# A change to a kernel

A Trainium2 kernel in raw Bass. Each change is traced through the code before it is run; then its result is given, and at the end why.

## The inputs

From the reference program:

~~~python
D_MODEL = 1024
BATCH = 1
SEQ = 512
DEPTH = 1
F32 = jnp.float32
EPS = 1e-6
MEM_LEN = 256
GRID_W = 64
CONV_W = 3
ML_HEADS = 4
ML_HEAD_DIM = 128
ML_WIDTH = ML_HEADS * ML_HEAD_DIM
ML_CHUNK = 64
NA_HEADS = 8
NA_HEAD_DIM = 64
NA_WIDTH = NA_HEADS * NA_HEAD_DIM
NA_WIN_ROWS_MAX = 8
NA_WIN_COLS = 16
XA_HEADS = 4
XA_HEAD_DIM = 128
XA_WIDTH = XA_HEADS * XA_HEAD_DIM
N_BRANCHES = 3
D_FF = 2816
IN_SPLITS = (ML_WIDTH, ML_WIDTH, ML_WIDTH, ML_WIDTH, 4 * ML_HEADS, 3 * NA_WIDTH, XA_WIDTH, N_BRANCHES * D_MODEL)
IN_WIDTH = sum(IN_SPLITS)
NEG_INIT = -1e30
DEPTH_2 = 2
N_A = DEPTH_2 // 2
N_B = DEPTH_2 - N_A
N_HEADS = 16
HEAD_DIM = D_MODEL // N_HEADS
Q_BLOCK = 128
_drawn_inputs = setup_inputs
def setup_inputs(seed=0):
    out = dict(first_inputs(seed))
    for name, value in second_inputs(seed + 1).items():
        if name != "x":
            out[name + "_2"] = value
    return out
def setup_inputs(seed=0):
    import zlib
    import numpy as np
    out = dict(_drawn_inputs(seed))
    spreads = {}
    factors = {'b_ml_igate': 8.0,
     'b_ml_conv': 7.156,
     'ml_norm_g': 2.826,
     'na_rpb': 5.397,
     'mem_norm_g': 8.0,
     'b_merge_gate': 8.0,
     'b_ffn_conv': 4.186,
     'attn_norm_2': 3.394,
     'ffn_norm_2': 5.395,
     'kv_norm_2': 28.728,
     'k_norm_2': 32.707,
     'q_norm_2': 27.253}
    for name, (base, spread) in spreads.items():
        noise = np.random.default_rng([zlib.crc32(name.encode()), seed]).standard_normal(out[name].shape)
        drawn = base * np.exp(spread * noise) if base else spread * noise
        out[name] = __import__('jax').numpy.asarray(drawn.astype(out[name].dtype))
    for name, factor in factors.items():
        out[name] = (out[name] * factor).astype(out[name].dtype)
    return out
~~~

## The kernel

This version passes the check below. Parts that the changes do not touch are left out, as marked.

~~~python
import numpy as np
import concourse.bass as bass
from concourse import mybir
F32 = mybir.dt.float32
F32R = mybir.dt.float32r
ALU = mybir.AluOpType
ACT = mybir.ActivationFunctionType
AX = mybir.AxisListType
P = 128
D = 1024
KB = D // P
S = 512
TB = S // P
M = 256
MB = M // P
F = 2816
FB = F // P
NSLOT = 4
LO_PARTS = 4
UW = KB * P
EPS = 1e-6
NEG = -1e30
ML_H, XA_H, FA_PAIRS, NA_PAIRS = 4, 4, 8, 4
ROWS, GRID = 8, 64
QC, KC = P // ROWS, M // ROWS
KEY0 = (0, 64, 192, 256)
# ... lines 27 to 32 stand in the diff
         ("bf", 1), ("kn", 1), ("qn", 1), ("fc10", FB), ("fc11", FB), ("fc12", FB), ("fc20", FB), ("fc21", FB),
         ("fc22", FB), ("fin", KB)]
COL, NCOL = {}, 0
for _n, _w in _COLS:
    COL[_n] = NCOL
    NCOL += _w
SLOTS = []
for _un in ("naq", "nak", "nav", "xq"):
    SLOTS.append(((_un, 0), None))
_na = [[("naq", _p + 1), ("nak", _p + 1), ("nav", _p + 1), (("xq", 1), ("memk", 0), ("memk", 2))[_p]] for _p in range(3)]
_na.append([("memv", 0), ("gate", 0), ("memv", 2), ("xq", 2)])
for _p, _units in enumerate(_na):
    for _s, _un in enumerate(_units):
        SLOTS.append((_un, ("na", _p, _s)))
# ... lines 47 to 98 left out
    if _prev is not None and _prev[0] in ("memv", "nav", "mlv"):
# ... lines 100 to 113 left out
U, O = {}, {}
_u, _o = NATT, NL1
for _n, _nu, _no in (("merge", len(MRG), len(MRG)), ("out", 8, 8), ("up0", 44, 44), ("down0", 24, 8), ("ain", 24, 24),
                     ("aout", 8, 8), ("up1", 44, 44), ("down1", 24, 8), ("f", 1, 1), ("fv", 8, 0), ("fa", 24, 0)):
    U[_n], O[_n] = _u, _o
# ... lines 119 to 132 left out
_o = O["fa"] + FA_L * FA_PAIRS
for _n, _nu, _no in (("bout", 8, 8), ("up2", 44, 44), ("down2", 24, 8)):
    U[_n], O[_n] = _u, _o
# ... lines 136 to 140 left out
def two_blocks(nc, A, out):
# ... lines 142 to 161 left out
    X = fixed("X", [P, KB, S])
    XH = fixed("XH", [P, KB, S], F32R)
    XL = fixed("XL", [P, KB, S], F32R)
    RAW = fixed("RAW", [P, NSLOT, UW])
    WH = fixed("WH", [P, NSLOT, UW], F32R)
    WL = fixed("WL", [P, NSLOT, UW], F32R)
# ... lines 168 to 227 left out
    FH = at("FH", 0, [P, FB, S], F32R)
    FL = at("FL", 44, [P, FB, S], F32R)
# ... lines 230 to 245 left out
    bank = [nc.alloc_psum_tensor(f"bank{b}", [P, S], F32) for b in range(8)]
    LB = bank[0:2]
    SB = bank[2:4]
    TRB = bank[4:6]
    OB = bank[6:8]
# ... lines 251 to 253 left out
    sem = nc.alloc_semaphore
    raw_full = [sem(f"raw_full{s}") for s in range(NSLOT)]
    hi_ready, lo_ready, unit_done = sem("hi_ready"), sem("lo_ready"), sem("unit_done")
    lin_free = sem("lin_free")
    par_ready = sem("par_ready")
    par_rest = sem("par_rest")
    x_in, par_in, mem_in, consts, masks = [sem(f"x_in{h}") for h in range(4)], sem("par_in"), [sem(f"mem_in{h}") for h in range(2)], sem("consts"), sem("masks")
    sq_ready, split_ready, parted = sem("sq_ready"), sem("split_ready"), sem("parted")
    xh_ready, x_sum = sem("xh_ready"), sem("x_sum")
    fin_sum = sem("fin_sum")
    norm_sum, r_ready = sem("norm_sum"), sem("r_ready")
    epi_done, half_act, v_src, v_ready = sem("epi_done"), sem("half_act"), sem("v_src"), sem("v_ready")
    extra_full = sem("extra_full")
    vn_in = [sem("vn_in0"), sem("vn_in1")]
    s_full, s_read, mx_ready, p_exp, p_ready = (sem(n) for n in ("s_full", "s_read", "mx_ready", "p_exp", "p_ready"))
    t_full, t_out, pv_done, o_free = sem("t_full"), sem("t_out"), sem("pv_done"), sem("o_free")
    bias_in = [sem("bias_in0"), sem("bias_in1")]
    bias_ready = sem("bias_ready")
    gate_dve, gate_act, gates_out, ue_in = sem("gate_dve"), sem("gate_act"), sem("gates_out"), sem("ue_in")
    e_ready, ms_full, ms_read, mp_ready, mpv_done, nd_free = (
        sem(n) for n in ("e_ready", "ms_full", "ms_read", "mp_ready", "mpv_done", "nd_free"))
    h_ready, h_rs, y_arg, y_done = (sem(n) for n in ("h_ready", "h_rs", "y_arg", "y_done"))
    yh_ready, yl_ready = sem("yh_ready"), sem("yl_ready")
    mg_arg, mg_act, mrg, mrg_hi, mrg_lo = (sem(n) for n in ("mg_arg", "mg_act", "mrg", "mrg_hi", "mrg_lo"))
    conv_ready, glu_ready, ff_ready, ffh_ready, ffl_ready = (
        sem(n) for n in ("conv_ready", "glu_ready", "ff_ready", "ffh_ready", "ffl_ready"))
    a_ready, ah_ready, al_ready = sem("a_ready"), sem("ah_ready"), sem("al_ready")
    fgate_dve, fgate_act, fc_out = sem("fgate_dve"), sem("fgate_act"), sem("fc_out")
    cb_in = [sem("cb_in0"), sem("cb_in1")]
    q_raw, q_sq, q_lo, q_sum, q_rs, fg_ready = (
        sem(n) for n in ("q_raw", "q_sq", "q_lo", "q_sum", "q_rs", "fg_ready"))
    col_sum, v_full, f_v, f_g, f_epi = (sem(n) for n in ("col_sum", "v_full", "f_v", "f_g", "f_epi"))
    fs_full, fs_read, fp_exp, fp_ready, ft_full, ft_out, fpv, fo_free, fy = (
        sem(n) for n in ("fs_full", "fs_read", "fp_exp", "fp_ready", "ft_full", "ft_out", "fpv", "fo_free",
# ... lines 288 to 294 stand in the diff
        return slice(2 * (g % 2) + j, 2 * (g % 2) + j + 1)
    def half_of(t, g, j):
        return t[:, j, M * (g % 2):M * (g % 2) + M]
    HBANK = [bank[4][:, 0:3 * (P + 1)].rearrange("p (q e) -> p q e", e=P + 1),
             bank[5][:, 0:3 * (P + 1)].rearrange("p (q e) -> p q e", e=P + 1),
             bank[6][:, 0:2 * (P + 1)].rearrange("p (q e) -> p q e", e=P + 1)]
    def h_place(d, q):
        return (d, q) if q < 3 else (2, d)
    def h_den(d, q):
        return 3 * d + q if q < 3 else 6 + d
    def mixer_bank(o):
        return {LEV[("nav", 0)]: bank[6], LEV[("xq", 0)]: bank[4]}.get(o, LB[o % 2])
    def width(u):
        j = u - U["merge"]
        return UW // 2 if 0 <= j < len(MRG) and MRG[j][0] == "br" else UW
    def blk(t, n):
        return t[:, bass.ds(n, 1), :].rearrange("p o s -> p (o s)")
# ... lines 312 to 315 left out
    def f_bank(p, use):
        return LB[(O["fa"] + FA_L * p + FA_USE[p][use]) % 2]
    BOUT = [bank[7], LB[O["bout"] % 2], LB[(O["bout"] + 1) % 2], bank[2], bank[3], bank[4], bank[5], bank[6]]
    def fa_slots(slot):
        for n in range(FA_SLOTS):
            slot(n // 3, n % 3, fa_step(n))
# ... lines 322 to 324 left out
    def _(sp):
        def load(u0, j, i, per, src, width):
            s = (u0 + j) % NSLOT
            if u0 + j >= NSLOT:
                sp.wait_ge(lo_ready, i * per + (u0 + j - NSLOT + 1))
            sp.dma_start(RAW[:, s, 0:width], src).then_inc(raw_full[s], 16)
        def stream(name, w, iters, per):
            with sp.Fori(0, iters) as i:
                for j in range(per):
                    load(U[name], j, i, per, w[bass.ds(i * per + j, 1), :, :].rearrange("o p n -> p (o n)"), UW)
        def stream_down(name, w):
            with sp.Fori(0, 2) as i:
                for j in range(12):
                    k0 = sum(DOWN_KC[:j % 3]) * P
                    kw = DOWN_KC[j % 3] * P
                    load(U[name], j, i, 12,
                         w[bass.ds(i * 4 + j // 3, 1), :, k0:k0 + kw].rearrange("o p n -> p (o n)"), kw)
        def load_x(n):
            sp.dma_start(X[:, 2 * n:2 * n + 2, :], A["x"][:, 2 * n:2 * n + 2, :]).then_inc(x_in[n], 16)
        for u in range(NATT):
# ... lines 345 to 348 left out
            if u == 3:
                sp.dma_start(PAR[:, FIRST_COLS:NCOL], A["par"][:, FIRST_COLS:NCOL]).then_inc(par_rest, 16)
            if UNITS[u] in BIAS_AFTER:
                p = BIAS_AFTER[UNITS[u]]
                if p >= 2:
                    sp.wait_ge(s_read, 2 * (SIDX[("na", p - 2, 3)] + 1))
                for j in range(2):
                    sp.dma_start(BN[p % 2][j][:, :, :], A["rpb"][p, :, j, :, :]).then_inc(bias_in[p % 2], 16)
            if u == 3:
                for h in range(2):
                    b = slice(h * KB // 2, (h + 1) * KB // 2)
                    sp.dma_start(MEMT[:, b, :], A["mem"][:, b, :]).then_inc(mem_in[h], 16)
            heads = {("mlk", 1): (0, 1), ("mg", 0): (2, 3)}.get(UNITS[u], ())
            if heads:
                if heads[0] == 0:
                    sp.wait_ge(gates_out, 16)
                    sp.wait_ge(o_free, NA_PAIRS)
                for h in heads:
                    for d in range(2):
                        row = gates_d[0, 32 * d + h, :]
                        sp.dma_start(UE[:, h, d, :], row.partition_broadcast(P)).then_inc(ue_in, 16)
# ... lines 370 to 383 left out
        def row_biases(pp):
            if pp == 0:
                sp.wait_ge(fc_out, 16)
            if pp >= 2:
                sp.wait_ge(fs_read, 2 * FA_G * (pp - 1))
            for h in range(2):
                sp.dma_start(CB[:, pp % 2, h, :], fc_d[2 * pp + h, :].partition_broadcast(P))\
                    .then_inc(cb_in[pp % 2], 16)
        for n in range(FA_SLOTS):
            load(U["fa"], n, 0, 0, A["w_fa"][n, :, :], UW)
            if n >= 6 and n % 3 == 0:
                row_biases(n // 3 - 2)
        for n in range(KB):
            load(U["bout"], n, 0, 0, A["w_bout"][n, :, :], UW)
            if n in (0, 3):
# ... lines 399 to 408 stand in the diff
            s = (u0 + j) % NSLOT
            pool.wait_ge(hi_ready, i * per + (u0 + j + 1))
            parts = LO_PARTS * width(u0 + j) // UW
            for c in range(parts):
                w = slice(c * UW // LO_PARTS, (c + 1) * UW // LO_PARTS)
                last = nc.gpsimd.tensor_tensor(WL[:, s, w], RAW[:, s, w], WH[:, s, w].bitcast(F32), ALU.subtract)
            last.then_inc(lo_ready, 1)
        def lo_forget():
            s = U["f"] % NSLOT
            pool.wait_ge(hi_ready, U["f"] + 1)
            raw, w = (t[:, s, :].rearrange("p (k c) -> p k c", c=P) for t in (RAW, WH))
            nc.gpsimd.tensor_tensor(w[:, :, 32:48], raw[:, :, 0:16], w[:, :, 0:16].bitcast(F32), ALU.subtract)\
                .then_inc(lo_ready, 1)
        def los(name, iters, per):
            with pool.Fori(0, iters) as i:
                for j in range(per):
                    lo(U[name], j, i, per)
# ... lines 426 to 472 left out
        def causal(dst, src):
            return nc.gpsimd.affine_select(out=dst, in_=src, compare_op=ALU.is_ge, fill=-NEG, base=0,
                                           pattern=[[0, 2], [-1, P]], channel_multiplier=1)
        def f_masks(pp, g):
# ... lines 477 to 481 left out
            b = slice((3 - g) * P, (4 - g) * P)
# ... lines 483 to 489 left out
        def lo_parted(n):
            s = (U["bout"] + n) % NSLOT
            pool.wait_ge(hi_ready, U["bout"] + n + 1)
            for w in [slice(c * 2 * P, min((c + 1) * 2 * P, KEND)) for c in range(LO_PARTS)]:
                nc.gpsimd.tensor_tensor(WL[:, s, w], RAW[:, s, w], WH[:, s, w].bitcast(F32), ALU.subtract)
            nc.gpsimd.tensor_tensor(WEL[:, n, :], RAW[:, s, KEND:UW], WEH[:, n, :].bitcast(F32), ALU.subtract)\
                .then_inc(lo_ready, 1)
# ... lines 497 to 504 left out
        los("down2", 2, 12)
    @block.scalar
    def _(act):
        A_ = nc.scalar.activation
        def hi(u0, j, i, per):
            if not isinstance(i, int) or u0 + j + i * per < NUNITS:
                s = (u0 + j) % NSLOT
                act.wait_ge(raw_full[s], i * (16 * per // NSLOT) + 16 * ((u0 + j) // NSLOT + 1))
                if u0 + j >= NSLOT:
                    act.wait_ge(unit_done, i * per + (u0 + j - NSLOT + 1))
                w = slice(0, width(u0 + j))
                A_(WH[:, s, w], RAW[:, s, w], ACT.Copy).then_inc(hi_ready, 1)
        AHEAD = 3
        LN_EXP = "natural_log_exp_and_others"
        def split(src, n, name, g, dst, width=S):
# ... lines 520 to 523 left out
            A_(dst, src, ACT.Identity, scale=g).then_inc(sq_ready, 1)
        def rstd(name, dst, width, inv):
# ... lines 526 to 530 left out
            A_(dst, TE[:, 0:width], ACT.Exp, scale=-0.5).then_inc(r_ready, 1)
# ... lines 532 to 534 left out
        def x_hi(n):
            if n % 2 == 0:
                act.wait_ge(x_in[n // 2], 16)
            A_(XH[:, n, :], X[:, n, :], ACT.Identity, scale=col("mix_g", n)).then_inc(xh_ready, 1)
        def x_square(n):
            if n >= 2:
                act.wait_ge(x_sum, n - 1)
            A_((SQ, TE)[n % 2][:], X[:, n, :], ACT.Square).then_inc(sq_ready, 1)
# ... lines 543 to 672 left out
        def residual(name, iters, per, outs, gain, last=False, unrolled=None, have=0):
            def body(i, at_end, after=None):
                for j in range(per):
# ... lines 676 to 679 left out
                    if (j + 1) % (per // outs) == 0:
                        n = j // (per // outs)
                        nn = i * outs + n
                        if not last:
                            act.wait_ge(lin_free, i * outs + (O[name] + n + 3))
                            act.wait_ge(split_ready, i * outs + (SPL[name] + n))
# ... lines 686 to 688 left out
                            A_(SQ[:], blk(X, nn), ACT.Square).then_inc(sq_ready, 1)
# ... lines 690 to 711 left out
        def up(name, l, iters, fn):
            with act.Fori(0, iters) as i:
                for n in range(2):
                    hi(U[name], 2 * n + AHEAD, i, 4)
                    act.wait_ge(conv_ready, i * 2 + (FB * l + n + 1))
                    A_(TD[:], TC[:], fn).then_inc(glu_ready, 1)
                    hi(U[name], 2 * n + 1 + AHEAD, i, 4)
                    act.wait_ge(ff_ready, i * 2 + (FB * l + n + 1))
                    A_(blk(FH, i * 2 + n), TA[:], ACT.Copy).then_inc(ffh_ready, 1)
# ... lines 721 to 723 left out
        with act.Fori(0, 2) as i:
            for n in range(4):
# ... lines 726 to 728 left out
                A_(blk(AH, i * 4 + n), TA[:], ACT.Copy).then_inc(ah_ready, 1)
        residual("aout", 2, 4, 4, "fg1")
        up("up1", 1, 11, ACT.Silu)
        def other_split(n):
            A_(AH[:, n, :], X[:, n, :], ACT.Identity, scale=col("ag1", n)).then_inc(ah_ready, 1)
        def during_down1(j):
            if j in (22, 23):
                act.wait_ge(unit_done, U["down1"] + j)
                for n in range(4) if j == 22 else range(4, KB - 1):
                    other_split(n)
        residual("down1", 2, 12, 4, "kvg", unrolled=during_down1)
# ... lines 740 to 746 left out
        def o_split(n):
            act.wait_ge(fy, n + 1)
            if n == 0:
                act.wait_ge(unit_done, U["fa"] + 3 * FA_LAST + 2)
            A_(AH[:, n, :], FY[:, n, :], ACT.Copy).then_inc(oh_ready, 1)
        def hi_parted(n):
            s = (U["bout"] + n) % NSLOT
            act.wait_ge(raw_full[s], 16 * ((U["bout"] + n) // NSLOT + 1))
            act.wait_ge(unit_done, U["bout"] + n - NSLOT + 1)
            if n == 0:
                act.wait_ge(fc_out, 16)
            A_(WH[:, s, 0:KEND], RAW[:, s, 0:KEND], ACT.Copy)
            A_(WEH[:, n, :], RAW[:, s, KEND:UW], ACT.Copy).then_inc(hi_ready, 1)
        def hi_behind(n):
            s = (U["bout"] + n) % NSLOT
            act.wait_ge(raw_full[s], 16 * ((U["bout"] + n) // NSLOT + 1))
            act.wait_ge(bout_read, n - NSLOT + 1)
            A_(WH[:, s, :], RAW[:, s, :], ACT.Copy).then_inc(hi_ready, 1)
# ... lines 765 to 785 left out
        def exps(pp, g):
            c = FA_G * pp + g
            for j in range(2):
                act.wait_ge(fs_read, 2 * c + j + 1)
                for n, (t, o) in enumerate(FA_PARTS[g]):
                    w, a = slice(o, o + P * (t + 1)), slice(2 * j + n, 2 * j + n + 1)
# ... lines 792 to 800 left out
        def values_out(h):
            for t in range(TB):
                if t < TB - 1:
                    act.wait_ge(v_full, (TB - 1) * h + t + 1)
                else:
                    act.wait_ge(unit_done, U["fv"] + 4 * h + 4)
# ... lines 807 to 818 left out
        def slot(p, s, c):
# ... lines 820 to 846 left out
        fa_slots(slot)
        exps(FA_LAST - 1, 2)
        head_rstd(FA_LAST, 1)
        hi_parted(AHEAD)
        turned(FA_LAST - 1, 2)
        out_gate(FA_LAST)
        o_split(FA_LAST - 1)
        exps(FA_LAST, 0)
        turned(FA_LAST, 0)
        exps(FA_LAST, 1)
        hi_behind(4)
        turned(FA_LAST, 1)
        exps(FA_LAST, 2)
        hi_behind(5)
        turned(FA_LAST, 2)
        hi_behind(6)
        hi_behind(7)
# ... lines 864 to 869 stand in the diff
        def split(src, n, name, g, h, l, width=S, acc=SS):
            c = SPL[name] + n
            dve.wait_ge(sq_ready, c + 1)
            v.tensor_tensor(acc[:, 0:width], acc[:, 0:width], (SQ, TE)[c % 2][:, 0:width], ALU.add)
            v.scalar_tensor_tensor(out=l, in0=src, scalar=g, in1=h.bitcast(F32), op0=ALU.mult,
                                   op1=ALU.subtract).then_inc(split_ready, 1)
        dve.sem_inc(lin_free, 2)
        v.memset(SS[:], 0.0)
        v.memset(TD[:, 0:M], 0.0)
        dve.drain()
        dve.wait_ge(par_in, 16)
        def x_lo(n):
            dve.wait_ge(xh_ready, n + 1)
            v.scalar_tensor_tensor(out=XL[:, n, :], in0=X[:, n, :], scalar=col("mix_g", n),
                                   in1=XH[:, n, :].bitcast(F32), op0=ALU.mult, op1=ALU.subtract)\
                .then_inc(split_ready, 1)
        def x_add(n):
            dve.wait_ge(sq_ready, n + 1)
            v.tensor_tensor(SS[:], SS[:], (SQ, TE)[n % 2][:], ALU.add).then_inc(x_sum, 1)
# ... lines 889 to 908 left out
        def read_lin(ev, out_, in1, scalar=None):
# ... lines 910 to 913 left out
            if scalar is None:
                v.tensor_tensor(out_, in0, in1, ALU.mult).then_inc(lin_free, 1)
            else:
                v.scalar_tensor_tensor(out=out_, in0=in0, scalar=scalar, in1=in1, op0=ALU.mult,
                                       op1=ALU.mult).then_inc(lin_free, 1)
        def conv3(c, taps, n, bias, off):
            mid = 0 - off
            w = [col(x, n) for x in taps]
            if bias is not None:
                v.tensor_scalar(TC[:], c[:], w[mid], col(bias, n), ALU.mult, ALU.add)
# ... lines 924 to 926 left out
            for k in range(3):
                d = k + off
                if d == 0:
                    continue
                dve.drain()
                if d < 0:
                    last = v.scalar_tensor_tensor(out=TC[:, -d:S], in0=c[:, 0:S + d], scalar=w[k],
                                                  in1=TC[:, -d:S], op0=ALU.mult, op1=ALU.add)
                else:
                    last = v.scalar_tensor_tensor(out=TC[:, 0:S - d], in0=c[:, d:S], scalar=w[k],
                                                  in1=TC[:, 0:S - d], op0=ALU.mult, op1=ALU.add)
            return last
        def half_done(kind, n, count):
            dve.wait_ge(y_arg, count)
            v.scalar_tensor_tensor(out=(Q if kind == "mlq" else K)[:, n % 2, :], in0=TA[:], scalar=1.0,
                                   in1=TC[:], op0=ALU.add, op1=ALU.mult)
        def head_out(h):
            dve.wait_ge(mpv_done, 4 * h + 4)
            for n, sl in ((0, slice(0, 3)), (1, slice(3, 6)), (2, slice(6, 8))):
# ... lines 946 to 949 left out
            for n, sl in ((0, slice(0, 3)), (1, slice(3, 6)), (2, slice(6, 8))):
# ... lines 951 to 959 left out
            for q in range(TB):
                b, n = h_place(1, q)
                c = h_den(1, q)
                last = v.scalar_tensor_tensor(out=HQ[:, q, :], in0=HBANK[b][:, n, 0:P], scalar=ND[:, c:c + 1],
                                              in1=HQ[:, q, :], op0=ALU.mult, op1=ALU.add)
# ... lines 965 to 970 left out
        def branch(gates, b, bank_):
            v.scalar_tensor_tensor(out=gates[b], in0=gates[b], scalar=1.0, in1=bank_[:], op0=ALU.add, op1=ALU.mult)\
                .then_inc(lin_free, 1)
            dve.drain()
            if b == 1:
                v.tensor_tensor(gates[0], gates[0], gates[1], ALU.add)
# ... lines 977 to 980 left out
        for t, (un, st) in enumerate(SLOTS):
# ... lines 982 to 984 left out
            if st and st[0] in ("xa", "na"):
# ... lines 986 to 988 left out
                for j in range(2):
# ... lines 990 to 996 left out
                    v.tensor_tensor_reduce(out=half_of(SX, g, j), in0=SB[j][:, 0:M], in1=b, scale=1.0, scalar=NEG,
                                           op0=ALU.add, op1=ALU.max, accum_out=MX[:, turn_of(g, j)])\
# ... lines 999 to 1008 left out
            for pk, pp, ps in done:
                if ps != 3:
                    continue
# ... lines 1012 to 1025 left out
            if st and st[0] == "ml":
# ... lines 1027 to 1032 left out
                b = SB[m % 2]
# ... lines 1034 to 1039 left out
                dg = slice(P * s, P * (s + 1))
# ... lines 1041 to 1047 left out
            if t == GATE_T + 1:
                v.tensor_scalar(GT[:, 0, :], TA[0:64, :], col("gb", 0, slice(0, 64)), None, ALU.add)
                v.tensor_scalar(TA[64:128, :], TA[64:128, :], col("gb", 0, slice(64, 128)), None, ALU.add)
# ... lines 1051 to 1053 left out
            if t == GATE_T + 3:
# ... lines 1055 to 1058 left out
                v.tensor_tensor_scan(GT[0:32, 2, :], TE[0:32, :], GT[0:32, 1, :], 0.0, ALU.mult, ALU.add)
                v.tensor_tensor_scan(GT[32:64, 2, ::-1], TE[32:64, :], GT[32:64, 1, ::-1], 0.0, ALU.mult,
                                     ALU.add)
            if t == GATE_T + 4:
# ... lines 1063 to 1068 left out
                v.tensor_tensor(GU[:, 1, :], GT[:, 2, :], GU[:, 0, :], ALU.add).then_inc(gate_dve, 1)
                dve.drain().then_inc(v_src, 1)
            if un:
                kind, n = un
                dve.wait_ge(unit_done, UIDX[un] + 1)
# ... lines 1074 to 1091 left out
                elif kind in ("mlq", "mlk"):
# ... lines 1093 to 1097 left out
                    if un in LATE_KEYS:
                        continue
# ... lines 1100 to 1109 left out
            for e in EXTRA[t]:
                extras += 1
                dve.wait_ge(extra_full, extras)
                b = LB[LEV[e] % 2]
                if e[0] == "ht":
                    v.scalar_tensor_tensor(out=Y[:, 8 + e[1], :], in0=SO[:, e[1] % 2, :], scalar=1.0, in1=b[:],
                                           op0=ALU.add, op1=ALU.mult).then_inc(lin_free, 1)
                    dve.drain().then_inc(y_done, 1)
                    continue
# ... lines 1119 to 1129 left out
                if kind == "gate":
                    v.tensor_scalar(d, b, -1.0, None, ALU.mult).then_inc(lin_free, 1)
                else:
                    v.tensor_copy(d, b).then_inc(lin_free, 1)
# ... lines 1134 to 1138 left out
        for j, (kind, n, b) in enumerate(MRG):
            gates = [EG[(3 * n + c) % EARLY][:] for c in range(3)]
            bank_ = LB[(O["merge"] + j) % 2]
            dve.wait_ge(unit_done, U["merge"] + j + 1)
            if kind == "mg":
                done += 1
                v.tensor_tensor(TA[:], bank_[:], R[:], ALU.mult).then_inc(lin_free, 1)
                dve.drain().then_inc(mg_arg, 1)
                dve.wait_ge(mg_act, done)
                continue
            branch(gates, b, bank_)
            if b == 2:
                v.tensor_tensor(gates[0], gates[0], gates[2], ALU.add)
                dve.drain()
                v.tensor_scalar(TA[:], gates[0], 0.5, None, ALU.mult).then_inc(mrg, 1)
                dve.wait_ge(mrg_hi, n + 1)
                v.tensor_tensor(GL[n][:], TA[:], GH[n][:].bitcast(F32), ALU.subtract).then_inc(mrg_lo, 1)
                dve.drain()
        def residual(name, iters, per, outs, gain, last=False, unrolled=None, banks=None):
            v.memset(SS[:], 0.0)
            if name == "down0":
                v.memset(TC[:], 0.0)
            dve.drain()
            def body(i):
                for n in range(outs):
# ... lines 1164 to 1171 stand in the diff
                        dve.wait_ge(sq_ready, i * outs + (SPL[name] + n + 1))
                        v.tensor_tensor(SS[:], SS[:], SQ[:], ALU.add)
                        if name == "down0":
                            v.tensor_tensor(TC[:], TC[:], TE[:], ALU.add)
# ... lines 1176 to 1182 stand in the diff
                with dve.Fori(0, iters) as i:
                    body(i)
            if not last:
                if name != "down0":
                    dve.drain()
                    v.tensor_copy(SSH[:], SS[:])
                    dve.drain()
                    v.tensor_tensor(SSL[:], SS[:], SSH[:].bitcast(F32), ALU.subtract).then_inc(parted, 1)
                dve.wait_ge(r_ready, NORM[name] + 1)
        def up(name, l, iters, off, taps, bias):
            with dve.Fori(0, iters) as i:
                for n in range(2):
                    nn = i * 2 + n
                    dve.wait_ge(unit_done, i * 4 + (U[name] + 2 * n + 1))
                    v.tensor_tensor(TA[:], LB[0 if (O[name] % 2) == 0 else 1][:], R[:], ALU.mult)\
                        .then_inc(lin_free, 1)
                    dve.drain()
                    conv3(TA, taps, nn, bias, off).then_inc(conv_ready, 1)
                    dve.wait_ge(unit_done, i * 4 + (U[name] + 2 * n + 2))
                    v.tensor_tensor(TE[:], LB[1 if (O[name] % 2) == 0 else 0][:], R[:], ALU.mult)\
                        .then_inc(lin_free, 1)
                    dve.drain()
                    dve.wait_ge(glu_ready, i * 2 + (FB * l + n + 1))
                    v.tensor_tensor(TA[:], TE[:], TD[:], ALU.mult).then_inc(ff_ready, 1)
                    dve.wait_ge(ffh_ready, i * 2 + (FB * l + n + 1))
                    v.tensor_tensor(blk(FL, nn), TA[:], blk(FH, nn).bitcast(F32), ALU.subtract).then_inc(ffl_ready, 1)
# ... lines 1209 to 1212 left out
        with dve.Fori(0, 2) as i:
            for n in range(4):
                for r, dst in enumerate((TE, TD, TA)):
                    j = 3 * n + r
                    dve.wait_ge(unit_done, i * 12 + (U["ain"] + j + 1))
                    v.tensor_tensor(dst[:], LB[(O["ain"] + j) % 2][:], SS[:], ALU.mult).then_inc(lin_free, 1)
# ... lines 1219 to 1224 left out
                v.scalar_tensor_tensor(out=blk(X, i * 4 + n), in0=blk(X, i * 4 + n), scalar=col("fin", i * 4 + n),
                                       in1=R[:], op0=ALU.mult, op1=ALU.mult)
                dve.wait_ge(ah_ready, i * 4 + (n + 1))
                v.tensor_tensor(blk(AL, i * 4 + n), TA[:], blk(AH, i * 4 + n).bitcast(F32), ALU.subtract)\
# ... lines 1229 to 1232 left out
        def other_split(n):
            dve.wait_ge(ah_ready, KB + n + 1)
            v.scalar_tensor_tensor(out=AL[:, n, :], in0=X[:, n, :], scalar=col("ag1", n),
                                   in1=AH[:, n, :].bitcast(F32), op0=ALU.mult, op1=ALU.subtract)\
                .then_inc(al_ready, 1)
        def during_down1(nn):
            if nn == KB - 1:
                for n in range(KB - 1):
                    other_split(n)
        residual("down1", 2, 12, 4, "kvg", unrolled=during_down1)
        v.memset(TE[0:16, :], 1.0)
        dve.wait_ge(unit_done, U["f"] + 1)
        v.tensor_tensor(FC[:, 2, :], LB[O["f"] % 2][32:48, :], R[32:48, :], ALU.mult)
        v.tensor_tensor(FC[:, 1, :], LB[O["f"] % 2][0:16, :], R[0:16, :], ALU.mult).then_inc(lin_free, 1)
        dve.drain()
        v.tensor_tensor(FC[:, 1, :], FC[:, 1, :], FC[:, 2, :], ALU.add)
        other_split(KB - 1)
        dve.drain()
        v.tensor_scalar(FC[:, 1, :], FC[:, 1, :], col("bf", 0, slice(0, 16)), None, ALU.add)
# ... lines 1252 to 1264 left out
        def raw_head(p, s, j):
            dve.wait_ge(unit_done, U["fa"] + 3 * p + j + 1)
            v.tensor_tensor(f_head(p, s), f_bank(p, f_name(p, s))[:], R[:], ALU.mult).then_inc(lin_free, 1)
# ... lines 1268 to 1271 left out
        def head_sums(p, s):
            dve.wait_ge(q_rs, 2 * p + s + 1)
            n = f_name(p, s)
            v.scalar_tensor_tensor(out=SS[:], in0=f_bank(p, n + "s")[:], scalar=64 * EPS, in1=TD[:],
                                   op0=ALU.add, op1=ALU.mult).then_inc(lin_free, 1)
# ... lines 1277 to 1279 left out
        def head_done(p, s):
# ... lines 1281 to 1284 left out
            v.scalar_tensor_tensor(out=head, in0=SS[:], scalar=1.5, in1=head, op0=ALU.add, op1=ALU.mult)\
                .then_inc(f_epi, 1)
        def mins(pp, g):
            c = FA_G * pp + g
            dve.wait_ge(f_mask, c + 1)
            for j in range(2):
# ... lines 1291 to 1293 left out
                for n, (t, o) in enumerate(FA_PARTS[g]):
                    w = slice(o, o + P * (t + 1))
                    bias = CB[:, pp % 2, j, 0:P * (t + 1)] if t else CD[:, pp % 2, j, :]
                    last = v.tensor_tensor_reduce(out=FX[:, j, w], in0=SB[j][:, w], in1=bias, scale=1.0, scalar=-NEG,
                                                  op0=ALU.add, op1=ALU.min,
                                                  accum_out=NX[:, 2 * j + n:2 * j + n + 1])
                last.then_inc(fs_read, 1)
        def shares(pp, g):
            c = FA_G * pp + g
            for j in range(2):
                dve.wait_ge(fp_exp, 2 * c + j + 1)
                a = slice(2 * j, 2 * j + len(FA_PARTS[g]))
                v.reciprocal(RI[:, a], RS[:, a])
                dve.drain()
                for n, (t, o) in enumerate(FA_PARTS[g]):
                    w = slice(o, o + P * (t + 1))
                    last = v.tensor_scalar(FX[:, j, w], FX[:, j, w], RI[:, 2 * j + n:2 * j + n + 1], None, ALU.mult)
                last.then_inc(fp_ready, 1)
        def gate_in(p, j):
            dve.wait_ge(unit_done, U["fa"] + 3 * p + j + 1)
            v.tensor_tensor(FG[:, p % 3, :], f_bank(p, "g")[:], R[:], ALU.mult).then_inc(lin_free, 1)
# ... lines 1315 to 1317 left out
        def slot(p, s, c):
# ... lines 1319 to 1371 left out
    def _(pe):
        mm = nc.tensor.matmul
        def unit(u0, j, i, per, kc, xh, xl, k0, dst, start=True, stop=True, width=S, ready=None, halfway=None):
            s = (u0 + j) % NSLOT
            pe.wait_ge(lo_ready, i * per + (u0 + j + 1))
            for k in range(kc):
                if halfway and k == kc // 2:
                    halfway()
                if ready:
                    pe.wait_ge(ready[0], ready[1] + k + 1)
                w = slice(k * P, (k + 1) * P)
                if isinstance(xh, list):
                    a, b = xh[k0 + k][:, 0:width], xl[k0 + k][:, 0:width]
                else:
                    a, b = xh[:, k0 + k, 0:width], xl[:, k0 + k, 0:width]
                mm(dst[:, 0:width], WH[:, s, w], a, start=start and k == 0, stop=False)
                mm(dst[:, 0:width], WH[:, s, w], b, start=False, stop=False)
                last = mm(dst[:, 0:width], WL[:, s, w], a, start=False, stop=stop and k == kc - 1)
            last.then_inc(unit_done, 1)
        def norm(name, src, width, total):
# ... lines 1392 to 1397 left out
            if name == "down0":
                mm(bank[6][:], ONES[:], TC[:], start=True, stop=True).then_inc(fin_sum, 1)
            if name in ("x", "mem", "down0"):
                mm(NB[:, 0:width], ONES[:], src, start=True, stop=True).then_inc(norm_sum, 1)
            else:
                pe.wait_ge(parted, NORM[name] - (1 if name == "out" else 2))
                mm(NB[:], ONER[:], SSH[:], start=True, stop=False)
                mm(NB[:], ONER[:], SSL[:], start=False, stop=True).then_inc(norm_sum, 1)
# ... lines 1406 to 1412 left out
        def products(st):
            kind, p, s = st
            g = SIDX[st]
            for j in range(2):
# ... lines 1417 to 1424 left out
                for k in range(MB):
                    if kind == "xa":
                        dst = OB[j][:, P * s:P * (s + 1)]
                        w = MV[:, k, (2 * p + j) * P:(2 * p + j + 1) * P]
                    else:
                        dst = OB[0][64 * j:64 * j + 64, P * s:P * (s + 1)]
# ... lines 1431 to 1433 left out
        def turn_extra(e):
            o = LEV[e]
            pe.wait_ge(lin_free, o + 1)
# ... lines 1437 to 1449 left out
            else:
                pe.wait_ge(v_src, VSRC[e[1:]] + 1)
                for k in range(MB if e[1] == "memv" else TB):
                    last = nc.tensor.transpose(LB[o % 2][:, P * k:P * (k + 1)], TC[:, P * k:P * (k + 1)], IDN[:])
# ... lines 1454 to 1465 left out
        def ml_products(h, s):
# ... lines 1467 to 1475 left out
            for d in range(2):
                for q in range(s, TB) if d == 0 else range(s + 1):
# ... lines 1478 to 1480 left out
                    last = mm(HBANK[b][:, n, :], (PT, PB)[d][:, m % 2, P * q:P * (q + 1)], V[:, h % 2, s, :],
                              start=first, stop=final)
            last.then_inc(mpv_done, 1)
        for t, (un, st) in enumerate(SLOTS):
            before = SLOTS[t - 1][1] if t else None
            if st and st[0] in ("xa", "na"):
# ... lines 1487 to 1490 left out
                for j in range(2):
                    if g >= 1:
                        pe.wait_ge(s_read, 2 * g + j - 1)
                    if kind == "xa":
                        h = 2 * p + j
                        mm(SB[j][:, 0:M], XQ[:, h, P * s:P * (s + 1)], MK[:, h, :], start=True, stop=True)\
                            .then_inc(s_full, 1)
                    else:
                        r = slice(64 * j, 64 * j + 64)
                        mm(SB[j][:, 0:M], QN[r, p % 2, P * s:P * (s + 1)], KN[r, p % 2, KEY0[s]:KEY0[s] + M],
                           start=True, stop=True)\
                            .then_inc(s_full, 1)
            if st and st[0] == "ml":
# ... lines 1504 to 1511 left out
                mm(SB[m % 2][:], K[:, h % 2, P * s:P * (s + 1)], Q[:, h % 2, :], start=True, stop=True)\
# ... lines 1513 to 1521 left out
            if un:
                o = LEV[un]
                if un not in (("nav", 0), ("xq", 0)):
                    pe.wait_ge(lin_free, o + 1)
                if un == ("memk", 0):
                    norm("mem", TD[:, 0:M], M, SPL["mem"] + KB)
                if t == 0:
                    for tt, part, ks in START_ORDER:
# ... lines 1530 to 1532 left out
                        if part == "w":
                            pe.wait_ge(lo_ready, tt + 1)
                        for k in ks:
                            w = slice(k * P, (k + 1) * P)
                            if part == "h":
                                pe.wait_ge(xh_ready, k + 1)
                                mm(bb[:], WH[:, tt, w], XH[:, k, :], start=k == 0, stop=False)
                            elif part == "l":
                                pe.wait_ge(split_ready, k + 1)
                                mm(bb[:], WH[:, tt, w], XL[:, k, :], start=False, stop=False)
                            else:
                                last = mm(bb[:], WL[:, tt, w], XH[:, k, :], start=False, stop=k == KB - 1)
                        if part == "w" and ks[-1] == KB - 1:
                            last.then_inc(unit_done, 1)
                elif t < 3:
                    pass
                elif t < 5:
                    b = mixer_bank(o)
                    pe.wait_ge(hi_ready, t + 1)
                    for k in range(KB):
                        w = slice(k * P, (k + 1) * P)
                        mm(b[:], WH[:, t % NSLOT, w], XH[:, k, :], start=k == 0, stop=False)
                        mm(b[:], WH[:, t % NSLOT, w], XL[:, k, :], start=False, stop=False)
                    pe.wait_ge(lo_ready, t + 1)
                    for k in range(KB):
                        last = mm(b[:], WL[:, t % NSLOT, k * P:(k + 1) * P], XH[:, k, :], start=False, stop=k == KB - 1)
                    last.then_inc(unit_done, 1)
                elif un[0] in ("memk", "memv"):
                    unit(0, UIDX[un], 0, 0, KB, MH, ML, 0, LB[o % 2], width=M)
                else:
                    unit(0, UIDX[un], 0, 0, KB, XH, XL, 0, mixer_bank(o))
# ... lines 1564 to 1570 left out
        for j, (kind, n, b) in enumerate(MRG):
            pe.wait_ge(lin_free, O["merge"] + j + 1)
            if kind == "mg":
                unit(U["merge"], j, 0, 0, KB, XH, XL, 0, LB[(O["merge"] + j) % 2])
            else:
                ready = (None if n else (yl_ready, 4 * b) if b < 2 else (mrg_lo, 0))
                unit(U["merge"], j, 0, 0, 4, YH, YL, 4 * b, LB[(O["merge"] + j) % 2], ready=ready)
        def linear(name, iters, per, xh, xl, ready, norm_of=None, halfway=None, two=0):
            def part(j, k0, k1):
                s = (U[name] + j) % NSLOT
                bank_ = LB[(O[name] + j) % 2]
                if k0 == 0:
                    pe.wait_ge(lin_free, O[name] + j + 1)
                    pe.wait_ge(lo_ready, U[name] + j + 1)
                for k in range(k0, k1):
                    pe.wait_ge(ready[0], ready[1] + k + 1)
                    w = slice(k * P, (k + 1) * P)
                    a, b = (xh[k][:], xl[k][:]) if isinstance(xh, list) else (xh[:, k, :], xl[:, k, :])
                    mm(bank_[:], WH[:, s, w], a, start=k == 0, stop=False)
                    mm(bank_[:], WH[:, s, w], b, start=False, stop=False)
                    last = mm(bank_[:], WL[:, s, w], a, start=False, stop=k == KB - 1)
                if k1 == KB:
                    last.then_inc(unit_done, 1)
# ... lines 1594 to 1598 left out
                    norm(norm_of, SS[:], S, SPL[norm_of] + KB)
                part(1, two, KB)
            def body(i, first):
                if first and two:
                    two_units()
                for j in range(2 if first and two else 0, per):
                    pe.wait_ge(lin_free, i * per + (O[name] + j + 1))
                    if first and j == 0:
                        unit(U[name], j, i, per, KB, xh, xl, 0, LB[O[name] % 2], ready=ready,
                             halfway=halfway)
                        if norm_of:
                            norm(norm_of, SS[:], S, SPL[norm_of] + KB)
                    else:
                        unit(U[name], j, i, per, KB, xh, xl, 0, LB[(O[name] + j) % 2])
# ... lines 1613 to 1626 stand in the diff
        linear("up0", 11, 4, XH, XL, after("out"), "out")
        down("down0", 0)
        linear("ain", 2, 12, XH, XL, after("down0"), "down0", two=3)
        linear("aout", 2, 4, AH, AL, (al_ready, 0), two=KB - 1)
        linear("up1", 11, 4, XH, XL, after("aout"), "aout")
        down("down1", 1)
        def forget_unit():
            s = U["f"] % NSLOT
            ready, have = after("down1")
            pe.wait_ge(lo_ready, U["f"] + 1)
            for k in range(KB):
                pe.wait_ge(ready, have + k + 1)
                w = slice(k * P, k * P + 48)
                mm(LB[O["f"] % 2][0:48, :], WH[:, s, w], XH[:, k, :], start=k == 0, stop=False)
                last = mm(LB[O["f"] % 2][0:48, :], WH[:, s, w], XL[:, k, :], start=False, stop=k == KB - 1)
            last.then_inc(unit_done, 1)
        def value_blocks(h, u, blocks):
            n = 4 * h + u
            slot = (U["fv"] + n) % NSLOT
            pe.wait_ge(lo_ready, U["fv"] + n + 1)
            for t in blocks:
                if h and u == 0:
                    pe.wait_ge(f_v, t + 1)
                for kk in range(2):
                    k = 2 * u + kk
                    a, b = XH[:, k, t * P:(t + 1) * P], XL[:, k, t * P:(t + 1) * P]
                    w = slice(kk * S, (kk + 1) * S)
                    mm(bank[2 + t][:], a, WH[:, slot, w], start=k == 0, stop=False)
                    mm(bank[2 + t][:], b, WH[:, slot, w], start=False, stop=False)
                    last = mm(bank[2 + t][:], a, WL[:, slot, w], start=False, stop=k == KB - 1)
                if t == TB - 1:
                    last.then_inc(unit_done, 1)
# ... lines 1659 to 1662 left out
        pe.wait_ge(lin_free, O["f"] + 1)
# ... lines 1664 to 1666 left out
        def f_scores(pp, g):
# ... lines 1668 to 1672 left out
            for j in range(2):
                if c >= 1:
                    pe.wait_ge(fs_read, 2 * c + j - 1)
                r = slice(64 * j, 64 * j + 64)
                for t, o in FA_PARTS[g]:
                    last = mm(SB[j][:, o:o + P * (t + 1)], FQ[r, pp % 2, P * t:P * (t + 1)],
# ... lines 1679 to 1689 left out
        def f_products(pp, g):
# ... lines 1691 to 1696 left out
            for t, o in FA_PARTS[g]:
                for k in range(t + 1):
                    for j in range(2):
                        last = mm(OB[0][64 * j:64 * j + 64, P * t:P * (t + 1)], FV[:, pp, k, 64 * j:64 * j + 64],
# ... lines 1701 to 1703 left out
        def f_unit(p, s):
            use = FA_UNITS[p][s]
            pe.wait_ge(lin_free, O["fa"] + FA_L * p + FA_USE[p][use] + 1)
            xh, xl = (XH, XL) if use == "k" else (AH, AL)
            unit(U["fa"], 3 * p + s, 0, 0, KB, xh, xl, 0, f_bank(p, use),
                 ready=(al_ready, KB) if p == 0 and s == 1 else None)
        def f_sums(p, s):
            use = f_name(p, s) + "s"
            pe.wait_ge(lin_free, O["fa"] + FA_L * p + FA_USE[p][use] + 1)
            pe.wait_ge(q_sq, 2 * p + s + 1)
            mm(f_bank(p, use)[:], BLK[:], SQH[:], start=True, stop=False)
            pe.wait_ge(q_lo, 2 * p + s + 1)
            mm(f_bank(p, use)[:], BLK[:], SQL[:], start=False, stop=True).then_inc(q_sum, 1)
        def bout(n, k0, k1):
            if k0 == 0:
                pe.wait_ge(lo_ready, U["bout"] + n + 1)
            slot = (U["bout"] + n) % NSLOT
            for k in range(k0, k1):
                if n == 0 or k == FA_LAST - 1:
                    pe.wait_ge(ol_ready, k + 1)
                w = slice(k * P, (k + 1) * P)
                mm(BOUT[n][:], WH[:, slot, w], AH[:, k, :], start=k == 0, stop=False)
                mm(BOUT[n][:], WH[:, slot, w], AL[:, k, :], start=False, stop=False)
                last = mm(BOUT[n][:], WL[:, slot, w], AH[:, k, :], start=False, stop=k == KB - 1)
            if k1 == KB:
                last.then_inc(unit_done, 1)
            elif k1 == KB - 1 and n < NSLOT:
                last.then_inc(bout_read, 1)
        def bout_ends():
            k = KB - 1
            pe.wait_ge(oh_ready, KB)
            for n in range(NSLOT):
                mm(BOUT[n][:], WEH[:, n, :], AH[:, k, :], start=False, stop=False)
                mm(BOUT[n][:], WEL[:, n, :], AH[:, k, :], start=False, stop=False)
            pe.wait_ge(ol_ready, KB)
            for n in range(NSLOT):
                mm(BOUT[n][:], WEH[:, n, :], AL[:, k, :], start=False, stop=True).then_inc(unit_done, 1)
        for t in range(TB):
            last = mm(bank[6][:, 2 * t:2 * t + 2], SS[:, t * P:(t + 1) * P], ONES[:, 0:2], start=True, stop=True)
# ... lines 1743 to 1745 left out
        def slot(p, s, c):
# ... lines 1747 to 1757 left out
        fa_slots(slot)
# ... lines 1759 to 1765 left out
        pe.wait_ge(lin_free, O["bout"] + 1)
# ... lines 1767 to 1769 left out
        pe.wait_ge(lin_free, O["bout"] + 2)
# ... lines 1771 to 1873 left out
~~~

## The check

Each version is built for the chip and then run in the instruction-level simulator with its race detector on. The run must end, and the outputs must be finite and agree with the reference within bounds. A version can fail by a data race, a semaphore race, a deadlock, NaN or inf, wrong values, a read of memory that it has not written, or a refusal by the build. The simulator fills memory that was never written with NaN and refuses most reads of bytes that still belong to an earlier tile.

## Change 1, to the kernel above

~~~diff
--- before.py
+++ after.py
@@ -27,6 +27,7 @@
 VAR = (0, 1, 1, 2)
 VCH = 7
 DOWN_KC = (8, 7, 7)
+END = S // 2
 _COLS = [("mix_g", KB), ("mem_g", KB), ("mlc0", 8), ("mlc1", 8), ("mlc2", 8), ("mlb", 8), ("mlg", 4),
          ("bmg", 24), ("fg0", KB), ("fc00", FB), ("fc01", FB), ("fc02", FB), ("fb0", FB), ("gb", 1),
          ("ag0", KB), ("ag1", KB), ("fg1", KB), ("fg2", KB), ("ac0", KB), ("ac1", KB), ("ac2", KB), ("kvg", KB),
@@ -288,7 +289,7 @@
                          "fy"))
     f_mask = sem("f_mask")
     oh_ready, ol_ready, bout_read = sem("oh_ready"), sem("ol_ready"), sem("bout_read")
-    out_done = sem("out_done")
+    out_done, end_part, end_sum = sem("out_done"), sem("end_part"), sem("end_sum")
     def col(name, n=0, rows=slice(0, P)):
         return PAR[rows, bass.ds(COL[name] + n, 1)]
     def turn_of(g, j):
@@ -399,10 +400,12 @@
                 row_biases(FA_LAST - 1 + n // 3)
         stream("up2", A["w_up2"], 11, 4)
         stream_down("down2", A["w_down2"])
-        for n in range(KB):
+        for n in range(KB - 1):
             sp.wait_ge(lin_free, O["down2"] + n + 3)
             sp.dma_start(out[n, :, :], X[:, n, :]).then_inc(out_done, 16)
-        sp.wait_ge(out_done, 16 * KB)
+        sp.wait_ge(end_sum, 1)
+        sp.dma_start(out[KB - 1, :, 0:END], X[:, KB - 1, 0:END]).then_inc(out_done, 16)
+        sp.wait_ge(out_done, 16 * (KB + 1))
     @block.gpsimd
     def _(pool):
         def lo(u0, j, i, per):
@@ -864,6 +867,8 @@
         residual("bout", 2, 4, 4, "fg2", unrolled=lambda j: None, have=KB - AHEAD)
         up("up2", 2, 11, ACT.Silu)
         residual("down2", 2, 12, 4, None, last=True)
+        act.wait_ge(lin_free, O["down2"] + KB + 2)
+        act.dma_start(out[KB - 1, :, END:S], X[:, KB - 1, END:S]).then_inc(out_done, 16)
     @block.vector
     def _(dve):
         v = nc.vector
@@ -1164,8 +1169,15 @@
                     nn = i * outs + n
                     if unrolled:
                         unrolled(nn)
+                    if last and i == 1 and n == outs - 1:
+                        dve.wait_ge(end_part, 1)
+                        v.tensor_tensor(X[:, nn, 0:END], X[:, nn, 0:END], LB[(O[name] + n) % 2][:, 0:END], ALU.add)\
+                            .then_inc(end_sum, 1)
                     dve.wait_ge(unit_done, i * per + (U[name] + (n + 1) * per // outs))
                     b = banks[nn] if banks else LB[(O[name] + n) % 2]
+                    if last and i == 1 and n == outs - 1:
+                        v.tensor_tensor(X[:, nn, END:S], X[:, nn, END:S], b[:, END:S], ALU.add).then_inc(lin_free, 1)
+                        continue
                     v.tensor_tensor(blk(X, nn), blk(X, nn), b[:], ALU.add).then_inc(lin_free, 1)
                     if not last:
                         dve.drain()
@@ -1176,7 +1188,7 @@
                         v.scalar_tensor_tensor(out=blk(XL, nn), in0=blk(X, nn), scalar=col(gain, nn),
                                                in1=blk(XH, nn).bitcast(F32), op0=ALU.mult, op1=ALU.subtract)\
                             .then_inc(split_ready, 1)
-            if unrolled or banks:
+            if unrolled or banks or last:
                 for i in range(iters):
                     body(i)
             else:
@@ -1613,14 +1625,35 @@
             body(0, True)
             with pe.Fori(1, iters) as i:
                 body(i, False)
+        def last_unit(u, dst):
+            slot, k0 = u % NSLOT, FB - DOWN_KC[2]
+            pe.wait_ge(lo_ready, u + 1)
+            for k in range(DOWN_KC[2]):
+                w = slice(k * P, (k + 1) * P)
+                parts = (slice(0, S),) if k < DOWN_KC[2] - 1 else (slice(0, END), slice(END, S))
+                for c in parts:
+                    skip = c.start > 0
+                    mm(dst[:, c], WH[:, slot, w], FH[:, k0 + k, c], start=False, stop=False, skip_group_check=skip)
+                    mm(dst[:, c], WH[:, slot, w], FL[:, k0 + k, c], start=False, stop=False, skip_group_check=skip)
+                    last = mm(dst[:, c], WL[:, slot, w], FH[:, k0 + k, c], start=False, stop=len(parts) == 2,
+                              skip_group_check=skip)
+                    if len(parts) == 2:
+                        last.then_inc(unit_done if c.stop == S else end_part, 1)
         def down(name, l):
+            if name == "down2":
+                down_part(name, l, 0, 12)
+                down_part(name, l, 1, 11)
+                last_unit(U[name] + 23, LB[(O[name] + 3) % 2])
+                return
             with pe.Fori(0, 2) as i:
-                for j in range(12):
-                    if j % 3 == 0:
-                        pe.wait_ge(lin_free, i * 4 + (O[name] + j // 3 + 1))
-                    k0 = sum(DOWN_KC[:j % 3])
-                    unit(U[name], j, i, 12, DOWN_KC[j % 3], FH, FL, k0, LB[(O[name] + j // 3) % 2],
-                         start=j % 3 == 0, stop=j % 3 == 2, ready=(ffl_ready, FB * l + k0) if j < 3 else None)
+                down_part(name, l, i, 12)
+        def down_part(name, l, i, units):
+            for j in range(units):
+                if j % 3 == 0:
+                    pe.wait_ge(lin_free, i * 4 + (O[name] + j // 3 + 1))
+                k0 = sum(DOWN_KC[:j % 3])
+                unit(U[name], j, i, 12, DOWN_KC[j % 3], FH, FL, k0, LB[(O[name] + j // 3) % 2],
+                     start=j % 3 == 0, stop=j % 3 == 2, ready=(ffl_ready, FB * l + k0) if j < 3 else None)
         def after(name):
             return (split_ready, SPL[name])
         linear("out", 2, 4, GH, GL, (mrg_lo, 4), two=KB - 1)
~~~

### Trace

1. The hunks, in order.
- `END = S // 2` gives 256.
- New semaphores `end_part` and `end_sum`.
- SP's tail stores blocks 0..6 as before. It then waits `end_sum` and stores columns 0:256 of block 7, and it waits for `16 * (KB + 1)` on `out_done`.
- ACT gains a wait on `lin_free` and a DMA of columns 256:512 of block 7.
- DVE `residual` adds block 7 in two halves for `last`, with `end_part` before the first half and `unit_done` before the second.
- DVE's `if unrolled or banks or last` makes down2 a Python loop.
- PE `down` is split into `down_part` plus `last_unit`. It touches LB[(O+3)%2], WH/WL and FH/FL.

2. Does `END` hide another name? The printed lines use `KEND`, and no other `END` appears in them. The slices 0:256 and 256:512 tile the 512 columns.

3. Output counts. SP issues seven whole-block stores, each waiting `O["down2"] + n + 3`. It then issues one half store, and ACT issues the other. That is 9 DMAs of 16, or 144, and the final wait is 16*9 = 144. `out_done` has no intermediate wait, so its mix of two queues cannot satisfy an early one. The full total requires every engine's completion from every DMA.

4. `lin_free` for ACT. DVE seeds it with `dve.sem_inc(lin_free, 2)`, so after block n of down2 it is O+n+3. For block 7 that is O+10, and ACT waits `O["down2"] + KB + 2` = O+10. The second-half add carries that increment, so ACT's DMA reads finished bytes. The first-half add carries `end_sum`, which SP awaits. The DMA of X columns 0:256 and the DVE write of 256:512 are disjoint bytes in SBUF. Both queues are HWDGE, and plain DMAs need nothing else.

5. DVE unrolling. With `i` an int, nn = i*4+n. At i=0, n=0 it waits U+3; at i=0, n=3 it waits U+12; at i=1, n=2 it waits 12+U+9. At i=1, n=3 it waits `end_part` >= 1, adds the first half, then waits `unit_done` >= U+24 and adds the rest. `continue` skips only the remaining per-block work, and the `not last` part does not apply here. `blk` takes `bass.ds(n, 1)` with an int, which `banks` and `unrolled` calls also give it. The two halves touch disjoint columns of X, so no read-after-write arises between the two adds. Each takes one PSUM input and one SBUF input, and both are legal on the Vector engine.

6. PE counts. `down_part(name, l, 0, 12)` covers units 0..11. `down_part(name, l, 1, 11)` covers j = 0..10, that is units 12..22. At i=1, j=9 it waits `lin_free` >= 4+O+3+1 = O+8, reached after block 5, the previous user of that bank. Then `last_unit(U+23, ...)` waits `lo_ready` >= U+24, the value `unit` would have used with i=1, j=11. k0 is 22-7 = 15, which equals 8+7. The destination LB[(O+3)%2] is the same bank as j=9 and j=10. For k = 0..5 it runs three full-width matmuls. For k=6 it runs three on 0:256, the last giving `end_part`, then three on 256:512, the last giving `unit_done`. The total is U+24, so nothing hangs. DVE's wait on `end_part` depends only on PE, and PE waits for nothing from DVE after that point.

7. Accumulation bits. Unit 21 (j=9) begins with start=True over 512 columns, so all bits of the bank are set. Every later matmul has start=False and adds. Per the Trainium skill's PSUM page, the last flag has no effect on the bits, so the stop on the first half does not disturb the second. The values are right if the accesses are clean. Is a stop on a half of the group accepted? `skip_group_check` is passed for the second half. The first half continues an open group. The printed lines do not settle it further, and no refusal is shown.

8. Who touches the bank between `end_part` and `unit_done`? PE increments `end_part` at the WL matmul on `dst[:, 0:256]`. Its next instructions are `mm(dst[:, c], WH[:, slot, w], FH[:, k0 + k, c], ...)` with c = 256:512, then FL, then WL. No wait sits between them. At the same time DVE, released by `end_part`, runs
`v.tensor_tensor(X[:, nn, 0:END], ..., LB[(O[name] + n) % 2][:, 0:END], ALU.add)`.
With n=3 this is LB[(O+3)%2], the very bank PE is writing. Both accesses cover all 128 partitions, hence all four quadrants.

9. Do disjoint columns save it? The bytes are 0:1024 against 1024:2048 of one 2 KiB bank. The Trainium skill's PSUM page says that a TensorE write and a VectorE read on one bank and quadrant collide even at disjoint columns. It reports an error and mostly wrong read data, and tells authors to guard by bank and quadrant rather than by address.

10. Could another wait order the pair? DVE's only wait before this read is `end_part`; its `unit_done` wait comes after the read. PE has no wait on `end_sum`. The overlap is therefore unordered: three 256-column matmuls are ready to issue as the DVE read starts. Nothing forces the collision to be absent, and the change's purpose is exactly this overlap.

11. Remaining places. down0 and down1 go through `down_part` inside `pe.Fori(0, 2)` with 12 units, the same instructions as before. ACT's residual for down2 has `last=True` and needs no added increment. `end_part` and `end_sum` each have one producer and are never cleared.

12. Weighing. Counts, indices, bits and output stores all close. The one fault found is the Vector read of columns 0:256 unordered against PE writes to columns 256:512 of the same PSUM bank and quadrants. The doubt is whether the detector judges by bank or by byte, with a smaller doubt over the group check. The forecast is a PSUM bank conflict reported as a data race.

Verdict before the run: it fails with a data race (chance of passing: 24 in 100).

### Result

The version failed with a data race.

~~~text
PsumBankConflict: PSUM bank conflict (core 0): DVE READ(bank1) and the earlier PE WRITE(bank1) both use PSUM bank 1, partitions 0-31, and nothing orders them: the earlier instruction is PE instruction #9383 and engine DVE is only synchronized with PE instructions through #9380.
Prior Instruction I-15854 :  PE Matmult out=[dt.float32@bank1_set+256:[[512, 128], [1, 256]]] in=[dt.float32r@FH_160_set+11008:[[11264, 128], [1, 256]], dt.float32r@WL_64_set+1792:[[4096, 128], [1, 128]]] start_tensor_calc=False stop_tensor_calc=True tile_size=(128, 128) tile_position=(0, 0)  update:S[unit_done]++1
Current Instruction I-8149 : DVE TensorTensor wait:S[end_part]>=1 out=[dt.float32@X_59_set+3584:[[4096, 128], [1, 256]]] in=[dt.float32@X_59_set+3584:[[4096, 128], [1, 256]], dt.float32@bank1_set:[[512, 128], [1, 256]]] op=AluOpType.add  update:S[end_sum]++1
~~~

## Trying a fix

Steps 8 to 10 found this. I-8149, the DVE add released by `end_part`, reads bank 1 columns 0:256; I-15854, PE #9383 carrying `unit_done`, writes columns 256:512. DVE is synchronized only through #9380. The unfinished columns must move to another bank so the overlap survives.

~~~diff
--- before.py
+++ after.py
@@ -1172,10 +1172,11 @@
                     if last and i == 1 and n == outs - 1:
                         dve.wait_ge(end_part, 1)
-                        v.tensor_tensor(X[:, nn, 0:END], X[:, nn, 0:END], LB[(O[name] + n) % 2][:, 0:END], ALU.add)\
+                        v.tensor_tensor(X[:, nn, :], X[:, nn, :], LB[(O[name] + n) % 2][:], ALU.add)\
                             .then_inc(end_sum, 1)
+                        dve.drain()
                     dve.wait_ge(unit_done, i * per + (U[name] + (n + 1) * per // outs))
                     b = banks[nn] if banks else LB[(O[name] + n) % 2]
                     if last and i == 1 and n == outs - 1:
-                        v.tensor_tensor(X[:, nn, END:S], X[:, nn, END:S], b[:, END:S], ALU.add).then_inc(lin_free, 1)
+                        v.tensor_tensor(X[:, nn, END:S], X[:, nn, END:S], SB[0][:, END:S], ALU.add).then_inc(lin_free, 1)
                         continue
                     v.tensor_tensor(blk(X, nn), blk(X, nn), b[:], ALU.add).then_inc(lin_free, 1)
@@ -1629,15 +1630,16 @@
             slot, k0 = u % NSLOT, FB - DOWN_KC[2]
             pe.wait_ge(lo_ready, u + 1)
-            for k in range(DOWN_KC[2]):
+            kc = DOWN_KC[2]
+            parts = [(k, slice(0, S), dst) for k in range(kc - 2)]
+            parts += [(kc - 1, slice(0, END), dst), (kc - 2, slice(0, S), dst), (kc - 1, slice(END, S), SB[0])]
+            for k, c, b in parts:
                 w = slice(k * P, (k + 1) * P)
-                parts = (slice(0, S),) if k < DOWN_KC[2] - 1 else (slice(0, END), slice(END, S))
-                for c in parts:
-                    skip = c.start > 0
-                    mm(dst[:, c], WH[:, slot, w], FH[:, k0 + k, c], start=False, stop=False, skip_group_check=skip)
-                    mm(dst[:, c], WH[:, slot, w], FL[:, k0 + k, c], start=False, stop=False, skip_group_check=skip)
-                    last = mm(dst[:, c], WL[:, slot, w], FH[:, k0 + k, c], start=False, stop=len(parts) == 2,
-                              skip_group_check=skip)
-                    if len(parts) == 2:
-                        last.then_inc(unit_done if c.stop == S else end_part, 1)
+                own = c.start > 0
+                stop = own or k == kc - 2
+                mm(b[:, c], WH[:, slot, w], FH[:, k0 + k, c], start=own, stop=False)
+                mm(b[:, c], WH[:, slot, w], FL[:, k0 + k, c], start=False, stop=False)
+                last = mm(b[:, c], WL[:, slot, w], FH[:, k0 + k, c], start=False, stop=stop)
+                if stop:
+                    last.then_inc(unit_done if own else end_part, 1)
         def down(name, l):
             if name == "down2":
~~~

`end_part` now follows PE's last write to bank 1, a full-width matmul that closes the group. The last three matmuls start their own group in bank 2, whose `bout` reader is ordered earlier through `lin_free`. The drain orders the two adds to X columns 256:512; SP reads only 0:256. Semaphore totals stay. The remaining risk is a use of bank 2 in a left-out line, or a second fault in the output stores; both seem small. Chance of passing: 86 in 100.

The patched version passed the check.

The run bears out that block 7's two banks are now each read only after their own writes end, though the patched version was not run on a chip. This cures the fault and keeps the overlap and both half stores. It gives up the half-width first add: `end_sum` now follows a 512-column add, and columns 256:512 are added twice with a `dve.drain()` between. The reordering of k = 5 and k = 6 was not tested alone. The printed lines show no other place to mend.

## Why change 1 failed

The Trainium skill's PSUM page gives the rule: a TensorE write and a VectorE read on one bank and the same partition quadrants must be ordered, even at disjoint columns. Before the change, one `unit_done` wait after all of block 7's matmuls stood ahead of its single add.

The fault is real on a chip whenever the two accesses overlap: the page measured this pairing at disjoint columns as `PSUM_COLLISION`, with readers mostly getting wrong data. This kernel was not run on one.

The trace in hindsight. The forecast was right. Step 8 decided it by setting the DVE read beside PE's three following matmuls on the same bank. Step 9 supplied the bank and quadrant rule, and step 10 found no wait that orders the pair.

The counts of steps 3, 4 and 6 hold: 7 + 1 + 1 = 9 stores give 144, block 7's `lin_free` is O+10, and `4+O+3+1` is O+8, reached after block 5, which uses the same LB bank.

The result settles step 12's doubt, since the detector judges by bank and partitions. It also shows that the run got as far as PE #9383, behind the stop on the first half, so step 7's open question about the group check produced no refusal. The patched version passes without `skip_group_check`, and no second fault showed.

To carry over. When a change lets VectorE or ScalarE access part of a matmul result early, check whether TensorE still has writes pending to any column of that bank in the same quadrants. Splitting by columns does not separate them, whereas different banks or different quadrants do, with each part read only after its own writes complete.
